# A change to a kernel

A Trainium2 kernel in raw Bass. Each change is traced through the code before it is run; then its result is given, and at the end why.

## The inputs

From the reference program:

~~~python
D_MODEL = 2048
BATCH = 1
SEQ = 256
DEPTH = 1
HEAD_DIM = 128
MIX_WIDTH = D_MODEL
DIFF_WIDTH = MIX_WIDTH // 4
DIL_WIDTH = MIX_WIDTH - DIFF_WIDTH
N_DIL_HEADS = DIL_WIDTH // HEAD_DIM
DIL_CONFIGS = ((128, 1), (512, 4), (2048, 16))
DIL_BLOCK = 64
DIFF_QK_DIM = 64
DIFF_V_DIM = 2 * DIFF_QK_DIM
N_DIFF_HEADS = DIFF_WIDTH // DIFF_V_DIM
DIFF_QK_WIDTH = N_DIFF_HEADS * 2 * DIFF_QK_DIM
IN_WIDTH = 3 * DIL_WIDTH + 2 * DIFF_QK_WIDTH + DIFF_WIDTH
Q_BLOCK = 128
ROPE_THETA = 500000.0
ROPE_FRACTION = 4
PEER_HEADS = 8
PEER_N_KEYS = 128
PEER_N_EXPERTS = PEER_N_KEYS * PEER_N_KEYS
PEER_KEY_DIM = 256
PEER_TOPK = 16
PEER_TOKEN_BLOCK = 64
LN_EPS = 1e-5
NEG_BIG = -1e30
DEEPNORM_ALPHA = (2.0 * DEPTH) ** 0.25
DEEPNORM_BETA = (8.0 * DEPTH) ** -0.25
kernel_name = "hybrid_dilated_diffattn_peer_encoder_layer"
_drawn_inputs = setup_inputs
def setup_inputs(seed: int = 0) -> dict:
    key = jax.random.key(seed)
    ks = jax.random.split(key, 20)
    f32 = jnp.float32
    def nrm(k, shape, scale):
        return jax.random.normal(k, shape, f32) * scale
    col_scale = jnp.concatenate([
        jnp.ones((2 * DIL_WIDTH,), f32), jnp.full((DIL_WIDTH,), DEEPNORM_BETA, f32),
        jnp.ones((2 * DIFF_QK_WIDTH,), f32), jnp.full((DIFF_WIDTH,), DEEPNORM_BETA, f32)])
    return {
        "x": nrm(ks[0], (BATCH, SEQ, D_MODEL), 1.0),
        "ln_emb_g": 1.0 + nrm(ks[1], (D_MODEL,), 0.02),
        "ln_emb_b": nrm(ks[2], (D_MODEL,), 0.02),
        "w_in": nrm(ks[3], (DEPTH, D_MODEL, IN_WIDTH), D_MODEL ** -0.5) * col_scale,
        "dil_norm_g": 1.0 + nrm(ks[4], (DEPTH, HEAD_DIM), 0.02),
        "lambda_q1": nrm(ks[5], (DEPTH, DIFF_QK_DIM), 0.1),
        "lambda_k1": nrm(ks[6], (DEPTH, DIFF_QK_DIM), 0.1),
        "lambda_q2": nrm(ks[7], (DEPTH, DIFF_QK_DIM), 0.1),
        "lambda_k2": nrm(ks[8], (DEPTH, DIFF_QK_DIM), 0.1),
        "subln_g": 1.0 + nrm(ks[9], (DEPTH, DIFF_V_DIM), 0.02),
        "w_out": nrm(ks[10], (DEPTH, MIX_WIDTH, D_MODEL), MIX_WIDTH ** -0.5 * DEEPNORM_BETA),
        "ln1_g": 1.0 + nrm(ks[11], (DEPTH, D_MODEL), 0.02),
        "ln1_b": nrm(ks[12], (DEPTH, D_MODEL), 0.02),
        "peer_w_query": nrm(ks[13], (DEPTH, D_MODEL, PEER_HEADS * PEER_KEY_DIM), D_MODEL ** -0.5),
        "peer_sub_keys": nrm(ks[14], (DEPTH, PEER_HEADS, 2, PEER_N_KEYS, PEER_KEY_DIM // 2), (PEER_KEY_DIM // 2) ** -0.5),
        "peer_u": nrm(ks[15], (DEPTH, PEER_N_EXPERTS, D_MODEL), D_MODEL ** -0.5),
        "peer_v": nrm(ks[16], (DEPTH, PEER_N_EXPERTS, D_MODEL), DEEPNORM_BETA),
        "ln2_g": 1.0 + nrm(ks[17], (DEPTH, D_MODEL), 0.02),
        "ln2_b": nrm(ks[18], (DEPTH, D_MODEL), 0.02),
    }
def setup_inputs(seed=0):
    import zlib
    import numpy as np
    out = dict(_drawn_inputs(seed))
    spreads = {}
    factors = {'lambda_q1': 8.0, 'subln_g': 3.18, 'ln2_g': 2.822, 'ln2_b': 2.841}
    for name, (base, spread) in spreads.items():
        noise = np.random.default_rng([zlib.crc32(name.encode()), seed]).standard_normal(out[name].shape)
        drawn = base * np.exp(spread * noise) if base else spread * noise
        out[name] = __import__('jax').numpy.asarray(drawn.astype(out[name].dtype))
    for name, factor in factors.items():
        out[name] = (out[name] * factor).astype(out[name].dtype)
    return out
~~~

## The kernel

This version passes the check below. Parts that the changes do not touch are left out, as marked.

~~~python
import math
from contextlib import ExitStack
import numpy as np
import concourse.bass as bass
from concourse import mybir
from concourse.alu_op_type import AluOpType as ALU
F32 = mybir.dt.float32
F32R = mybir.dt.float32r
BF16 = mybir.dt.bfloat16
U32 = mybir.dt.uint32
ACT = mybir.ActivationFunctionType
AX_X = mybir.AxisListType.X
ds = bass.ds
P = 128
D = 2048
S = 256
T = S // P
KT = D // P
# ... lines 19 to 33 left out
N_KEYS = 128
# ... lines 35 to 50 left out
def shape_constants():
# ... lines 52 to 63 left out
    for half in (HALF_DIL, HALF_DIFF):
        exponent = np.arange(0, 2 * half, 2, dtype=np.float32) / np.float32(2 * half)
# ... lines 66 to 73 left out
        self.sem, self.n = sem, 0
# ... lines 75 to 78 left out
def encoder_layer(nc, x, ln_emb_g, ln_emb_b, w_in, dil_norm_g, lambda_q1, lambda_k1, lambda_q2, lambda_k2,
# ... lines 80 to 92 left out
    def place(name, shape, dt, offset):
        return nc.alloc_sbuf_tensor_at(name, shape, dt, offset=offset)
# ... lines 95 to 114 left out
    KB = 1024
    HT0 = ONEHOT0 + 8 * KB
    assert at[0] <= HT0, at[0] - HT0
    ident = cst[:, C_ID:C_ID + P]
    R0 = HT0 + 32 * KB
    hT = place("hT", [P, KT, 2 * S], F32R, HT0)
    h = place("h", [P, T, D], F32, R0)
    w_raw = place("w_raw", [P, 4, CHUNK_KT, GROUP], F32, R0 + 16 * KB)
    w_hi = place("w_hi", [P, 2, CHUNK_KT, GROUP], F32R, R0 + 48 * KB)
    w_lo = place("w_lo", [P, 2, CHUNK_KT, GROUP], F32R, R0 + 64 * KB)
    ln_gb = place("ln_gb", [P, 2, D], F32, R0 + 80 * KB)
    g_row = place("g_row", [1, D], F32, R0 + 96 * KB)
    one_row = place("one_row", [1, P], F32, R0 + 112 * KB)
    proj = place("proj", [P, T, IN_WIDTH], F32, R0 + 96 * KB)
    qkT_half = [place("qkT_a", [P, 8, 2, S], F32, R0 + 80 * KB), place("qkT_b", [P, 8, 2, S], F32, R0 + 144 * KB)]
    mixed = place("mixed", [P, T, D], F32, HT0)
    scores = place("scores", [P, 2, T, S], F32, HT0 + 16 * KB)
    probs = place("probs", [P, 2, 2, T, S], F32, HT0 + 20 * KB)
    probsT = place("probsT", [P, 2, T, S], F32, HT0 + 28 * KB)
    rope_tmp = place("rope_tmp", [P, 2, 256], F32, R0 + 160 * KB)
    mixT = place("mixT", [P, KT, 2 * S], F32R, R0 + 48 * KB)
    wo_hi = place("wo_hi", [P, 2, CHUNK_KT, GROUP], F32R, R0 + 96 * KB)
    wo_lo = place("wo_lo", [P, 2, CHUNK_KT, GROUP], F32R, R0 + 120 * KB)
    query = place("query", [P, T, D], F32, R0 + 96 * KB)
    queryT = place("queryT", [P, KT, S], F32, R0 + 112 * KB)
    keys = place("keys", [P, 2 * PEER_HEADS, P], F32, R0 + 144 * KB)
    keysT = place("keysT", [P, 2 * PEER_HEADS, N_KEYS], F32, R0 + 152 * KB)
    UNITS = T * PEER_HEADS
    key_scores = place("key_scores", [P, UNITS, 2, N_KEYS], F32, R0 + 96 * KB)
    TK = R0 + 112 * KB
    unit_s = place("unit_s", [P, 2, N_KEYS], F32, TK)
# ... lines 146 to 154 left out
    pick_sums = place("pick_sums", [P, UNITS, TOPK], F32, TK + 9216)
    gate_e = place("gate_e", [P, UNITS, TOPK], F32, TK + 10240)
    gate_s = place("gate_s", [P, 2, UNITS], F32, TK + 11264)
    gates = place("gates", [P, N_KEYS, S], F32, R0)
    oh_first = place("oh_first", [P, 4, P], F32R, ONEHOT0)
    oh_gate = place("oh_gate", [P, 4, 2, P], F32R, ONEHOT0 + 2 * KB)
    oh_second = place("oh_second", [P, 4, P], BF16, ONEHOT0 + 6 * KB)
    gate_sum = place("gate_sum", [P, 2, P], F32, ONEHOT0 + 7 * KB)
    e_raw = place("e_raw", [P, 2, D], F32, R0 + 128 * KB)
    uT_hi = place("uT_hi", [P, 4, 4, P], F32R, R0 + 144 * KB)
    uT_lo = place("uT_lo", [P, 4, 4, P], F32R, R0 + 152 * KB)
# ... lines 166 to 176 stand in the diff
        if not (isinstance(n, int) and n == 0):
            eng.wait_ge(s, n)
    def broadcast_rows(v):
        return v.rearrange("o d -> (o d)").partition_broadcast(P)
    def f(ap):
        return ap.bitcast(F32)
    def quarter_stats(chain, src, q):
        for t in range(T):
            n = chain.step(nc.vector.bn_stats(stats[:, t, q, :], src[:, t, q * 512:(q + 1) * 512]))
        return n
# ... lines 187 to 195 left out
    def norm_quarter(dve, chain, buf, gb, q, normed):
        c = slice(q * 512, (q + 1) * 512)
        for t in range(T):
            n = chain.step(nc.vector.scalar_tensor_tensor(buf[:, t, c], buf[:, t, c], meanvar[:, t, 0:1],
                                                          gb[:, 0, c], ALU.subtract, ALU.mult))
# ... lines 201 to 206 left out
    def turn_pe(pe, src, normed, sem_turned, sem_lo):
        for j in range(KT // 2):
# ... lines 209 to 212 left out
            for t in range(T):
                for k in range(2):
                    kt = 2 * j + k
                    last = nc.tensor.transpose(turn_bank(j)[:, k * S + t * P:k * S + (t + 1) * P],
                                               src[:, t, kt * P:(kt + 1) * P], ident)
            last.then_inc(sem_turned, 1)
    def turn_act(act, dst, sem_turned, sem_hi, after={}):
        for j in range(KT // 2):
            act.wait_ge(sem_turned, j + 1)
            nc.scalar.copy(dst[:, 2 * j:2 * j + 2, 0:S], turn_bank(j).rearrange("p (k s) -> p k s", k=2)
# ... lines 223 to 225 left out
    def turn_dve(dve, dst, j, sem_hi, sem_lo):
        dve.wait_ge(sem_hi, j + 1)
        nc.vector.tensor_tensor(dst[:, 2 * j:2 * j + 2, S:2 * S], turn_bank(j).rearrange("p (k s) -> p k s", k=2),
                                f(dst[:, 2 * j:2 * j + 2, 0:S]), ALU.subtract).then_inc(sem_lo, 1)
# ... lines 230 to 238 left out
    class Stream:
# ... lines 240 to 247 left out
        def load(self, sp, g, c):
            sp.dma_start(w_raw[:, c, :, :].unsqueeze(2), self.w[:, c, :, ds(g, 1), :]).then_inc(self.loaded[c], 16)
# ... lines 250 to 252 left out
        def steps_of(self, eng, body):
            body(0, True, self.steps == 1)
            if self.steps > 2:
                with eng.Fori(1, self.steps - 1) as i:
                    body(i, False, False)
            if self.steps > 1:
                body(self.steps - 1, False, True)
        def sp(self, sp):
            def body(i, first, last):
                for u in range(1 if last else 2):
                    for c in range(CHUNKS):
                        sp.wait_ge(self.lo[c % 2], i * 4 + (2 * u + c // 2 + 1))
                        self.load(sp, i * 2 + (u + 1), c)
            self.steps_of(sp, body)
        def hi_part(self, c):
            return nc.scalar.copy(self.w_hi[:, c % 2, :, :], w_raw[:, c, :, :]).then_inc(self.hi[c % 2], 1)
        def lo_part(self, c, maker=nc.vector):
            s = c % 2
            return maker.tensor_tensor(self.w_lo[:, s, :, :], w_raw[:, c, :, :], f(self.w_hi[:, s, :, :]),
                                       ALU.subtract).then_inc(self.lo[s], 1)
# ... lines 273 to 275 left out
        def presplit_piece_act(self, act, c, k):
            if k == 0:
                act.wait_ge(self.loaded[c], 16)
            ins = nc.scalar.copy(self.w_hi[:, c, k, :], w_raw[:, c, k, :])
            if k == CHUNK_KT - 1:
                ins.then_inc(self.hi[c], 1)
        def presplit_piece_lo(self, eng, maker, c, k):
            if k == 0:
                eng.wait_ge(self.hi[c], 1)
            ins = maker.tensor_tensor(self.w_lo[:, c, k, :], w_raw[:, c, k, :], f(self.w_hi[:, c, k, :]), ALU.subtract)
# ... lines 286 to 290 left out
        def split_act(self, act, after_chunk):
            def body(i, first, last):
                for u in range(2):
                    for c in range(CHUNKS):
                        if not (first and u == 0 and c < 2):
                            act.wait_ge(self.loaded[c], i * 32 + 16 * (u + 1))
                            act.wait_ge(self.used[c % 2], i * 4 + (2 * u + c // 2))
                            self.hi_part(c)
                        after_chunk(i, first, last, u, c)
            self.steps_of(act, body)
        def split_dve(self, dve, after_chunk):
            def body(i, first, last):
                for u in range(2):
                    for c in range(CHUNKS):
                        if not (first and u == 0 and c < 2):
                            dve.wait_ge(self.hi[c % 2], i * 4 + (2 * u + c // 2 + 1))
                            self.lo_part(c)
                        after_chunk(i, first, last, u, c)
            self.steps_of(dve, body)
        def read_after(self, eng, read):
            def after_chunk(i, first, last, u, c):
                if c == 1 and not (first and u == 0):
# ... lines 313 to 315 left out
                if last and u == 1 and c == CHUNKS - 1:
# ... lines 317 to 319 left out
        def pe(self, pe, actT, after_chunk=lambda i, first, last, u, c: None):
            def body(i, first, last):
                for u in range(2):
                    for c in range(CHUNKS):
                        s = c % 2
                        pe.wait_ge(self.lo[s], i * 4 + (2 * u + c // 2 + 1))
                        if c == 0 and not first:
                            pe.wait_ge(self.read_out[u], i)
                        for k in range(CHUNK_KT):
                            kt = c * CHUNK_KT + k
                            for t in range(T):
                                hi, lo = (actT[:, kt, b + t * P:b + (t + 1) * P] for b in (0, S))
                                o = self.acc[:, u, t, :]
                                nc.tensor.matmul(o, hi, self.w_hi[:, s, k, :], start=(kt == 0), stop=False)
                                nc.tensor.matmul(o, hi, self.w_lo[:, s, k, :], start=False, stop=False)
                                mm = nc.tensor.matmul(o, lo, self.w_hi[:, s, k, :], start=False,
                                                      stop=(kt == KT - 1))
                        mm.then_inc(self.used[s], 1)
                        after_chunk(i, first, last, u, c)
            self.steps_of(pe, body)
# ... lines 340 to 343 left out
    out_stream = Stream("w_out", w_out, D // GROUP, stream_acc, wo_hi, wo_lo)
    query_stream = Stream("w_query", w_query, D // GROUP, stream_acc, w_hi, w_lo)
# ... lines 346 to 354 left out
    with nc.Block() as block:
        @block.sync
        def _(sp):
            sp.dma_start(g_row[:], ln_emb_g.rearrange("(o d) -> o d", o=1)).then_inc(s_lng, 16)
            for q in range(4):
                c = slice(q * 512, (q + 1) * 512)
# ... lines 361 to 370 left out
        def _(pool):
# ... lines 372 to 378 left out
        def _(dve):
# ... lines 380 to 395 left out
        def _(act):
            for q in range(4):
                act.wait_ge(s_gm, q + 1)
                nc.scalar.copy(ln_gb[:, 0, q * 512:(q + 1) * 512], stream_acc[:, q // 2, q % 2, :]).then_inc(s_g1, 1)
# ... lines 400 to 402 left out
        def _(pe):
# ... lines 404 to 413 left out
    with nc.Block() as block:
        @block.sync
        def _(sp):
# ... lines 417 to 420 left out
        def _(act):
            read = in_stream.read_after(act, lambda g, acc: nc.scalar.copy(proj[:, :, ds(g * GROUP, GROUP)], acc))
            def copy_heads(k):
                for hd in range(4 * k, 4 * k + 4):
                    act.wait_ge(s_qt, hd + 1)
                    nc.scalar.copy(qkT_half[hd // 8][:, hd % 8, :, :],
                                   turn_bank(hd).rearrange("p (a s) -> p a s", a=2)).then_inc(s_qe, 1)
            def after_chunk(i, first, last, u, c):
                if last and u == 1 and c >= 1:
                    copy_heads(c - 1)
                if last and u == 1 and c == 3:
                    copy_heads(3)
                read(i, first, last, u, c)
# ... lines 434 to 437 left out
        def _(dve):
            def rope(t, col, heads, width, half, tab):
                v = proj[:, t, col:col + heads * width].rearrange("p (a w) -> p a w", w=width)
                x1, x2 = v[:, :, 0:half], v[:, :, half:2 * half]
                base = C_ROPE - C_KEPT + t * ROPE_W + tab
                cos = att_cst[:, base:base + half].unsqueeze(1).broadcast_to([P, heads, half])
                sin = att_cst[:, base + half:base + 2 * half].unsqueeze(1).broadcast_to([P, heads, half])
                x1_sin, x2_sin = (rope_tmp[:, j, 0:heads * half].rearrange("p (a w) -> p a w", w=half)
# ... lines 446 to 452 left out
                chain.step(nc.vector.tensor_tensor(x1, x1, x2_sin, ALU.subtract))
                n = chain.step(nc.vector.tensor_tensor(x2, x2, x1_sin, ALU.add))
                dve.wait_ge(chain.sem, n)
            def after_chunk(i, first, last, u, c):
                if first and u == 0 and c == 0:
                    dve.wait_ge(s_lame, 1)
                    n = chain.step(nc.vector.tensor_tensor(lams[:, 4:5], lams[:, 3:4], lams[:, 2:3], ALU.subtract))
                    dve.wait_ge(chain.sem, n)
                    chain.step(nc.vector.tensor_scalar(lams[:, 5:6], lams[:, 4:5], LAM_INIT, None, ALU.subtract))
                if not (last and u == 0 and c < 3):
# ... lines 463 to 476 left out
        def _(pe):
            def after_chunk(i, first, last, u, c):
                k = head_set(u, c) if last else None
# ... lines 480 to 514 left out
    with nc.Block() as block:
        @block.sync
        def _(sp):
            out_stream.prefetch(sp)
        @block.vector
        def _(dve):
# ... lines 521 to 557 left out
            def outputs(u):
# ... lines 559 to 563 left out
                else:
                    nc.vector.tensor_tensor(o, i, rden[:, u, 0:2].unsqueeze(2).broadcast_to([P, T, DH]),
# ... lines 566 to 573 left out
            def mix_lo(u):
                dve.wait_ge(s_mh, u + 1)
                nc.vector.scalar_tensor_tensor(mixT[:, u, S:2 * S], mix_bank(u), mix_gain(u),
                                               f(mixT[:, u, 0:S]), ALU.mult, ALU.subtract).then_inc(s_ml, 1)
# ... lines 578 to 587 left out
        def _(pool):
            for u in range(HEADS):
# ... lines 590 to 596 left out
                nc.gpsimd.tensor_tensor(v, v, rms[:, u, :].unsqueeze(2).broadcast_to([P, T, DH]), ALU.mult
# ... lines 598 to 601 left out
        def _(act):
# ... lines 603 to 616 left out
            def copy_turned(u):
# ... lines 618 to 620 left out
                nc.scalar.copy(probsT[:, u % 2, :, :], turn_ps[:, u % 2, :].rearrange("p (k q) -> p k q", k=T)
# ... lines 622 to 635 left out
        def _(pe):
            def score(u):
# ... lines 638 to 646 left out
                else:
                    for m in range(2):
                        r = slice(m * DIFF_DQ, (m + 1) * DIFF_DQ)
# ... lines 650 to 697 left out
    with nc.Block() as block:
        @block.sync
        def _(sp):
# ... lines 701 to 710 left out
        def _(pool):
# ... lines 712 to 715 left out
        def _(act):
            out_stream.split_act(act, lambda *a: None)
            for j in range(4):
                act.wait_ge(s_kt, j + 1)
                nc.scalar.copy(keysT[:, 4 * j:4 * j + 4, :], turn_bank(j).rearrange("p (a n) -> p a n", a=4)
# ... lines 721 to 727 left out
        def _(dve):
            residual = out_stream.read_after(dve, lambda g, acc: nc.vector.scalar_tensor_tensor(
                h[:, :, ds(g * GROUP, GROUP)], h[:, :, ds(g * GROUP, GROUP)], ALPHA, acc, ALU.mult, ALU.add))
            stats_at = [0]
            def after_chunk(i, first, last, u, c):
                residual(i, first, last, u, c)
                g = 2 * i + u
                for q in ([g - 1] if c == 1 and g >= 1 else []) + ([g] if last and u == 1 and c == CHUNKS - 1 else []):
# ... lines 736 to 742 left out
        def _(pe):
            out_stream.pe(pe, mixT)
            pe.wait_ge(s_keys, 16)
            for j in range(4):
                for k in range(4):
                    ins = nc.tensor.transpose(turn_bank(j)[:, k * P:(k + 1) * P], keys[:, 4 * j + k, :], ident)
                ins.then_inc(s_kt, 1)
            pe.wait_ge(s_kte, 4)
            turn_pe(pe, h, s_n4, s_t4, s_l4)
    if blocks < 5:
        return
    s_qt5, s_qe5, s_ks = (sem("choice_" + n) for n in ("q_turned", "q_copied", "scores"))
    u_rows = peer_u.rearrange("(a b) d -> a b d", b=N_KEYS)
    v_rows = peer_v.rearrange("(a b) d -> a b d", b=N_KEYS)
    s_kse = [sem(f"choice_scores_copied{a}") for a in range(2)]
    u_loaded = [sem(f"u_loaded{s}") for s in range(2)]
    with nc.Block() as block:
        @block.sync
        def _(sp):
            query_stream.sp(sp)
            for s in range(2):
                sp.dma_start(e_raw[:, s, :], u_rows[:, s, :]).then_inc(u_loaded[s], 16)
            sp.wait_ge(s_spill, 16)
        def copy_scores(eng, copy, j):
            eng.wait_ge(s_ks, j + 1)
            copy(key_scores[:, 2 * j:2 * j + 2, :, :], spare_ps[:, j % 2, :].rearrange(
                "p (u c n) -> p u c n", u=2, c=2)).then_inc(s_kse[j % 2], 1)
        @block.scalar
        def _(act):
            read = query_stream.read_after(act, lambda g, acc: nc.scalar.copy(query[:, :, ds(g * GROUP, GROUP)], acc))
            def copy_query(g):
                for a in range(2):
                    act.wait_ge(s_qt5, 2 * g + a + 1)
                    nc.scalar.copy(queryT[:, 4 * g + 2 * a:4 * g + 2 * a + 2, :],
                                   turn_ps[:, a, :].rearrange("p (k s) -> p k s", k=2)).then_inc(s_qe5, 1)
            def after_chunk(i, first, last, u, c):
                read(i, first, last, u, c)
# ... lines 780 to 784 left out
            for j in range(0, 8, 2):
                copy_scores(act, nc.scalar.copy, j)
        @block.vector
        def _(dve):
# ... lines 789 to 792 left out
        def _(pe):
# ... lines 794 to 804 left out
            def after_chunk(i, first, last, u, c):
# ... lines 806 to 822 left out
    STEPS = N_KEYS // 2
    PREP = UNITS
    GATE0 = PREP + 1
    GATE_STEPS = S // 8
    GATE1 = GATE0 + GATE_STEPS
    up_turned = [sem(f"u_turned{s}") for s in range(4)]
    up_hi = [sem(f"u_hi{s}") for s in range(4)]
    up_lo = [sem(f"u_lo{s}") for s in range(4)]
    up_used = [sem(f"u_used{s}") for s in range(4)]
    h2_out = [sem(f"score_lo_copied{a}") for a in range(2)]
# ... lines 833 to 846 stand in the diff
    def token(i, k):
        return i * 8 + (k - 8 * GATE0)
    def pair(i, b):
        return i * 4 + (b - 4 * GATE0)
    def wait_past(eng, s, n):
        if not (isinstance(n, int) and n < 1):
            eng.wait_ge(s, n)
    def made(a):
        return spare_ps[:, a, :].rearrange("p (t h n) -> p t h n", t=2, h=2)
    def expert_steps(eng, body):
# ... lines 857 to 859 left out
        body(PREP, TURN)
        body(GATE0, GATE_FIRST)
        with eng.Fori(GATE0 + 1, GATE1) as i:
            body(i, GATES)
        body(GATE1, GATE_AFTER)
        with eng.Fori(GATE1 + 1, STEPS - 1) as i:
            body(i, PLAIN)
        body(STEPS - 1, LAST)
    with nc.Block() as block:
        @block.sync
        def _(sp):
            def body(i, kind):
                for a in range(2):
                    sp.wait_ge(up_turned[3], i * 2 + (a + 1))
                    if kind == LAST:
                        sp.dma_start(e_raw[:, a, :], v_rows[:, a, :]).then_inc(v_loaded[a], 16)
                    else:
                        sp.dma_start(e_raw[:, a, :].unsqueeze(1), u_rows[:, ds(i * 2 + (2 + a), 1), :]
                                     ).then_inc(u_loaded[a], 16)
            expert_steps(sp, body)
        @block.gpsimd
        def _(pool):
            nc.gpsimd.memset(gates[:, 2 * GATE0:96, :], 1.0).then_inc(s_ones, 1)
            def key_numbers(i):
                pool.wait_ge(eq_made, i + 1)
                nc.gpsimd.tensor_tensor(pick_eq[:], pick_eq[:], top_if[:].unsqueeze(2).broadcast_to(
                    [P, 2, TOPK, TOPK]), ALU.mult).then_inc(numbers_out, 1)
            key_numbers(0)
            with pool.Fori(1, UNITS) as i:
                key_numbers(i)
            pool.wait_ge(s_pkt, T)
            nc.gpsimd.memset(gates[:, 96:N_KEYS, :], 1.0).then_inc(s_ones, 1)
        @block.tensor
        def _(pe):
            def turn(i, k):
                s, a = k % 4, (k // 4) % 2
                if s == 0:
                    pe.wait_ge(u_loaded[a], i * 16 + 16 * (k // 8 + 1))
                wait_used(pe, up_lo[s], i * 2 + k // 4)
                for j in range(4):
                    c = (4 * s + j) * P
                    ins = nc.tensor.transpose(tq[:, s, j * P:(j + 1) * P], e_raw[:, a, c:c + P], ident)
                ins.then_inc(up_turned[s], 1)
            def score(i, k):
                s, a = k % 4, k // 4
                pe.wait_ge(up_lo[s], i * 2 + (k // 4 + 1))
                if s == 0:
                    wait_used(pe, h_sum[a], i)
                for j in range(4):
                    kt = 4 * s + j
                    nc.tensor.matmul(turn_ps[:, a, :], uT_hi[:, s, j, :], hT[:, kt, :],
# ... lines 911 to 932 left out
            def body(i, kind):
                for k in range(8):
                    if not (kind == LAST and k >= 6):
                        turn(i, k + 2)
                    score(i, k)
                    if kind == TURN and k == 4:
                        turn_picks()
                    if kind in (GATE_FIRST, GATES):
                        gate_matrix(i, k)
            expert_steps(pe, body)
        @block.scalar
        def _(act):
            def finish(i, a, first):
                act.wait_ge(up_used[3], i * 2 + (a + 1))
                if not first:
                    act.wait_ge(h_sum[1 - a], i + a)
                nc.scalar.copy(act_tmp[:, a, :], turn_ps[:, a, S:2 * S]).then_inc(h2_out[a], 1)
            def gelu(i, a, gated):
# ... lines 951 to 954 left out
                else:
                    nc.scalar.activation(gates[:, ds(i * 2 + a, 1), :], src.unsqueeze(1), ACT.Gelu
                                         ).then_inc(h_gelu[a], 1)
            def copy_unit(i):
                nc.scalar.copy(unit_s[:].unsqueeze(1), key_scores[:, ds(i, 1), :, :]).then_inc(unit_in, 1)
            def scale(i, k):
                act.wait_ge(oh_ready, token(i, k) + 1)
                for part in range(2):
                    ins = nc.scalar.activation(oh_gate[:, k % 4, part, :], oh_second[:, k % 4, :], ACT.Copy,
                                               scale=f(pickT[:, 2 + part, ds(token(i, k), 1)]))
                ins.then_inc(oh_scaled, 1)
            def copy_lo(i, b):
                act.wait_ge(g_made, pair(i, b) * 2 + 2)
                wait_past(act, g_mult, pair(i, b))
                nc.scalar.copy(gate_sum[:], made(b % 2)[:, :, 1, :]).then_inc(g_lo_out, 1)
            def body(i, kind):
                if kind in (FIRST, PICKS):
                    wait_used(act, up_lo[0], i * 2)
                    copy_unit(i)
                for k in range(8):
                    s = k % 4
                    act.wait_ge(up_turned[s], i * 2 + (k // 4 + 1))
                    wait_used(act, up_used[s], i * 2 + k // 4)
                    nc.scalar.copy(uT_hi[:, s, :, :], tq[:, s, :].rearrange("p (j n) -> p j n", j=4)
                                   ).then_inc(up_hi[s], 1)
                    if kind == GATE_FIRST and k == 1:
                        act.wait_ge(s_prep, 3)
                    if k == 0 and kind in (GATES, GATE_AFTER):
                        scale(i - 1, 7)
                    if k >= 1 and kind in (GATE_FIRST, GATES):
                        scale(i, k - 1)
                    if k in (0, 2) and kind in (GATES, GATE_AFTER):
                        copy_lo(i - 1, 2 + k // 2)
                    if k in (4, 6) and kind in (GATE_FIRST, GATES):
                        copy_lo(i, k // 2 - 2)
                    if k == 2 and kind != FIRST:
                        finish(i - 1, 1, False)
                    if k == 3 and kind != FIRST:
                        gelu(i - 1, 1, kind >= GATES)
                    if k == 6:
                        finish(i, 0, kind == FIRST)
                    if k == 7:
                        gelu(i, 0, kind >= GATE_FIRST)
                    if kind == TURN and k == 0:
                        act.wait_ge(s_ge, 1)
                        nc.scalar.activation(gate_e[:], gate_e[:], ACT.Exp).then_inc(s_gs, 1)
                    if kind == TURN and k == 7:
                        for t in range(T):
                            act.wait_ge(s_pkt, t + 1)
                            nc.scalar.copy(pickT[:, 0:3, t * P:(t + 1) * P], spare_ps[:, t, 0:3 * P].rearrange(
                                "p (a k) -> p a k", a=3)).then_inc(s_pke, 1)
# ... lines 1006 to 1014 stand in the diff
        def _(dve):
            def add(i, a):
                dve.wait_ge(h2_out[a], i + 1)
                nc.vector.tensor_tensor(act_tmp[:, a, :], turn_ps[:, a, 0:S], act_tmp[:, a, :], ALU.add
                                        ).then_inc(h_sum[a], 1)
            def gate(i, a):
                dve.wait_ge(h_gelu[a], i + 1)
                g = gates[:, ds(i * 2 + a, 1), :]
                nc.vector.tensor_tensor(g, g, act_tmp[:, a, :].unsqueeze(1), ALU.mult).then_inc(h_gated, 1)
            def one_hots(i, k):
                wait_past(dve, g_made, token(i, k) - 3)
                nc.vector.tensor_scalar(oh_first[:, k % 4, :], count_row, f(pickT[:, 0, ds(token(i, k), 1)]), None,
                                        ALU.is_equal)
                nc.vector.tensor_scalar(oh_second[:, k % 4, :], count_row, f(pickT[:, 1, ds(token(i, k), 1)]), None,
# ... lines 1029 to 1032 left out
            def multiply_in(i, b):
                dve.wait_ge(g_sum, pair(i, b) + 1)
                g = gates[:, :, ds(i * 8 + (2 * b - 8 * GATE0), 2)].rearrange("p n t -> p t n")
                nc.vector.tensor_tensor(g, g, gate_sum[:], ALU.mult).then_inc(g_mult, 1)
            def picks(i, k):
# ... lines 1038 to 1058 left out
                elif k == 3:
                    nc.vector.tensor_tensor(cand[:], tv[:, 0, :].unsqueeze(2).broadcast_to([P, TOPK, TOPK]),
                                                 tv[:, 1, :].unsqueeze(1).broadcast_to([P, TOPK, TOPK]), ALU.add)
# ... lines 1062 to 1079 left out
                elif k == 7:
                    dve.drain()
                    nc.vector.tensor_tensor(
                        pick_eq[:], cst[:, C_IOTA16:C_IOTA16 + TOPK].unsqueeze(1).unsqueeze(1).broadcast_to(
                            [P, 2, TOPK, TOPK]),
                        pick_ijf[:].unsqueeze(3).broadcast_to([P, 2, TOPK, TOPK]), ALU.is_equal).then_inc(eq_made, 1)
                    nc.vector.tensor_copy(pick_sums[:, ds(i, 1), :], pick_v[:].unsqueeze(1))
                    dve.drain()
            def sum_numbers(i):
                nc.vector.tensor_reduce(pick[:, 0:2, ds(i, 1), :], pick_eq[:].unsqueeze(2), AX_X, ALU.add)
                dve.drain()
            def softmax(k):
                if k == 0:
                    nc.vector.tensor_tensor(gate_e[:], pick_sums[:], pick_sums[:, :, 0:1].broadcast_to(
                        [P, UNITS, TOPK]), ALU.subtract).then_inc(s_ge, 1)
                if k == 2:
# ... lines 1096 to 1100 left out
                    nc.vector.tensor_tensor(pick[:, 2, :, :], gate_e[:], gate_s[:, 1, :].unsqueeze(2).broadcast_to(
                        [P, UNITS, TOPK]), ALU.mult).then_inc(s_pick, 1)
            def body(i, kind):
                for k in range(8):
# ... lines 1105 to 1110 left out
                    nc.vector.tensor_tensor(uT_lo[:, s, :, :], tq[:, s, :].rearrange("p (j n) -> p j n", j=4),
                                            f(uT_hi[:, s, :, :]), ALU.subtract).then_inc(up_lo[s], 1)
# ... lines 1113 to 1118 left out
                    if kind == GATE_FIRST and k == 0:
                        dve.wait_ge(s_pke, T)
                        nc.vector.tensor_tensor(
                            pickT[:, 3, :].rearrange("p (t n) -> p t n", t=T), spare_ps[:, :, 2 * P:3 * P],
                            f(pickT[:, 2, :]).rearrange("p (t n) -> p t n", t=T), ALU.subtract).then_inc(s_prep, 1)
# ... lines 1124 to 1154 left out
                    gate(i, 1)
            expert_steps(dve, body)
    if blocks < 8:
        return
    s_h1in, s_gb8, s_var8, s_root8, s_shift, s_unit, s_gain, s_done = (sem("ln2_" + n) for n in (
        "h1_in", "gb_in", "var", "root", "shift", "unit", "gain", "stored"))
    s_n8 = [sem(f"ln2_normed{t}") for t in range(T)]
    s_y0 = sem("y_of_first_tokens")
    def y_bank(t, q):
        if q < 2:
            return stream_acc[:, q, t, :]
# ... lines 1166 to 1173 stand in the diff
            body(i, False, False)
        body(STEPS - 1, False, True)
# ... lines 1176 to 1191 stand in the diff
                for t in range(T):
                    sp.wait_ge(s_n8[t], q + 1)
                    sp.dma_start(out_v[:, t, q * 512:(q + 1) * 512], final[:, t, q * 512:(q + 1) * 512]
                                 ).then_inc(s_done, 16)
            sp.wait_ge(s_done, 16 * 4 * T)
        @block.gpsimd
        def _(pool):
            def inverse_root(t):
                pool.wait_ge(s_var8, t + 1)
                nc.gpsimd.tensor_tensor(rstd[:, t, 1:2], rstd[:, t, 0:1], mhalf[:, 0:1], ALU.pow).then_inc(s_root8, 1)
            inverse_root(0)
            pool.wait_ge(s_gb8, 32)
            for q in range(4):
                c = slice(q * 512, (q + 1) * 512)
                pool.wait_ge(s_unit, q + 1)
                nc.gpsimd.tensor_tensor(final[:, 0, c], final[:, 0, c], ln2_gb[:, 0, c], ALU.mult).then_inc(s_gain, 1)
                if q == 1:
                    inverse_root(1)
                if q < 3:
                    pool.wait_ge(s_gain, q + 1)
                    nc.gpsimd.tensor_tensor(final[:, 0, c], final[:, 0, c], ln2_gb[:, 1, c], ALU.add
                                            ).then_inc(s_n8[0], 1)
        @block.scalar
# ... lines 1215 to 1225 stand in the diff
                c = slice(q * 512, (q + 1) * 512)
                nc.scalar.activation(final[:, 0, c], final[:, 0, c], ACT.Identity, bias=rstd[:, 0, 0:1],
                                     scale=rstd[:, 0, 1:2]).then_inc(s_unit, 1)
        @block.vector
# ... lines 1230 to 1249 stand in the diff
                                                                  ALU.mult, ALU.add))
                    if q >= 1:
                        dve.wait_ge(chain.sem, n - (1 if q == 1 else 2))
                        p = slice((q - 1) * 512, q * 512)
                        n = chain.step(nc.vector.bn_stats(stats[:, t, q - 1, :], final[:, t, p]))
                    if t == 1 and q == 0:
                        dve.wait_ge(s_root8, 1)
                        nc.vector.tensor_scalar(rstd[:, 0, 0:1], rstd[:, 0, 1:2], meanvar[:, 0, 0:1], -1.0,
                                                ALU.mult, ALU.mult).then_inc(s_shift, 1)
                dve.wait_ge(chain.sem, n)
# ... lines 1260 to 1263 left out
            last = None
            for q in range(5):
                if q < 4:
                    c = slice(q * 512, (q + 1) * 512)
                    n = chain.step(nc.vector.scalar_tensor_tensor(
                        final[:, 1, c], final[:, 1, c], meanvar[:, 1, 0:1], ln2_gb[:, 0, c],
                        ALU.subtract, ALU.mult))
                if q == 1:
                    dve.wait_ge(s_root8, 2)
                if q >= 1:
                    dve.wait_ge(chain.sem, last)
                    c = slice((q - 1) * 512, q * 512)
# ... lines 1276 to 1281 left out
                last = n
        @block.tensor
        def _(pe):
            def hi_v_hi(s, t, start):
                for q in range(4):
                    nc.tensor.matmul(y_bank(t, q), a_hi[:, s, t * P:(t + 1) * P], v_hi[:, s, q * 512:(q + 1) * 512],
                                     start=start, stop=False)
            def hi_v_lo(s, t, stop=False):
                for q in range(4):
                    ins = nc.tensor.matmul(y_bank(t, q), a_hi[:, s, t * P:(t + 1) * P],
                                           v_lo[:, s, q * 512:(q + 1) * 512], start=False, stop=stop)
                return ins
            def lo_v_hi(s, t, stop=False):
                for q in range(4):
                    ins = nc.tensor.matmul(y_bank(t, q), a_lo[:, s, t * P:(t + 1) * P],
# ... lines 1297 to 1312 stand in the diff
                    s = a % 2
                    if first and a == 0:
                        for t in range(T):
                            ins = as_parts_come(i, a, t, True, False)
                    else:
                        wait_tile(i, a)
                        for t in range(T):
# ... lines 1320 to 1332 stand in the diff
_INS = ["x", "ln_emb_g", "ln_emb_b", "w_in", "dil_norm_g", "lambda_q1", "lambda_k1", "lambda_q2", "lambda_k2",
        "subln_g", "w_out", "ln1_g", "ln1_b", "peer_w_query", "peer_sub_keys", "peer_u", "peer_v", "ln2_g", "ln2_b"]
_LAYERED = {"w_in", "w_out", "peer_w_query", "peer_sub_keys", "peer_u", "peer_v"}
def kernel(**inputs):
    import concourse.bacc as _bacc
    from concourse.bass_utils import run_bass_kernel_spmd as _run
    nc = _bacc.Bacc("TRN2", target_bir_lowering=False, num_devices=1)
    arrays, args = {}, []
    for name in _INS:
        a = np.ascontiguousarray(inputs[name])
# ... lines 1343 to 1352 left out
    args.append(nc.dram_tensor("h1_spill", (S, D), F32, kind="Internal").ap())
    args.append(nc.dram_tensor("out_0_dram", (1, S, D), F32, kind="ExternalOutput").ap())
# ... lines 1355 to 1357 left out
~~~

## The check

Each version is built for the chip and then run in the instruction-level simulator with its race detector on. The run must end, and the outputs must be finite and agree with the reference within bounds. A version can fail by a data race, a semaphore race, a deadlock, NaN or inf, wrong values, a read of memory that it has not written, or a refusal by the build. The simulator fills memory that was never written with NaN and refuses most reads of bytes that still belong to an earlier tile. The race detector takes semaphore waits and drains, with what follows from them, as order. Queue order serves between TensorE's matmuls and transposes, except in the row-tile case below; on another engine it does not order a compute instruction's write after an earlier compute instruction's read, whatever the distance. It also counts as data races, when nothing orders them, two engines on one PSUM bank and 32-partition quadrant, reads included; two matmuls from different row tiles of one tiling mode into one bank and quadrant; and two Pool instructions in which different Q7 cores both read or both write the same 16 partitions, the cores being counted from each operand's start partition. A wait on an engine's compute instruction covers its earlier compute instructions. Most reads of SBUF or PSUM bytes last written under another tensor's name are refused, padding included.

## Change 1, to the kernel above

~~~diff
--- before.py
+++ after.py
@@ -166,11 +166,12 @@
     act_tmp = place("act_tmp", [P, 2, S], F32, R0 + 160 * KB)
     v_hi = place("v_hi", [P, 2, D], F32R, HT0)
     v_lo = place("v_lo", [P, 2, D], F32R, HT0 + 16 * KB)
-    h1 = place("h1", [P, T, D], F32, R0 + 144 * KB)
+    v_raw = place("v_raw", [P, 4, D], F32, R0 + 128 * KB)
     a_hi = place("a_hi", [P, 2, S], F32R, R0 + 160 * KB)
     a_lo = place("a_lo", [P, 2, S], F32R, ONEHOT0)
     final = place("final", [P, T, D], F32, R0)
     ln2_gb = place("ln2_gb", [P, 2, D], F32, R0 + 16 * KB)
+    h1 = place("h1", [P, T, D], F32, R0 + 32 * KB)
     sem = nc.alloc_semaphore
     chain = Chain(sem("vector_chain"))
     def wait_used(eng, s, n):
@@ -833,14 +834,13 @@
     h_sum = [sem(f"score_summed{a}") for a in range(2)]
     h_gelu = [sem(f"score_gelu{a}") for a in range(2)]
     h_gated = sem("score_gated")
-    v_loaded = [sem(f"v_loaded{s}") for s in range(2)]
+    v_loaded = [sem(f"v_loaded{s}") for s in range(4)]
     unit_in, eq_made, numbers_out = (sem("pick_" + n) for n in ("unit_in", "positions", "numbers"))
     s_prep, s_ge, s_gs, s_pick, s_pkt, s_pke, s_ones = (sem("pick_" + n) for n in (
         "gate_chain", "exps_in", "exps", "done", "turned", "copied", "ones"))
     oh_ready, oh_scaled, g_made = (sem("token_" + n) for n in ("onehots", "scaled", "gates_made"))
     g_lo_out, g_sum, g_mult = (sem("pair_" + n) for n in ("lo_copied", "summed", "multiplied"))
-    s_vhi, s_vlo, s_ahi, s_alo, s_vused = ([sem(f"{n}{s}") for s in range(2)] for n in (
-        "v_hi", "v_lo", "a_hi", "a_lo", "v_used"))
+    s_vhi, s_vlo, s_ahi, s_alo, s_vused = (sem(n) for n in ("v_hi", "v_lo", "a_hi", "a_lo", "v_used"))
     tq = stream_acc[:].rearrange("p a t n -> p (a t) n")
     count_row = cst[:, C_IOTA:C_IOTA + P]
     FIRST, PICKS, TURN, GATE_FIRST, GATES, GATE_AFTER, PLAIN, LAST = range(8)
@@ -1006,9 +1006,9 @@
                 if kind == LAST:
                     finish(i, 1, False)
                     act.wait_ge(h_gated, 2 * (STEPS - GATE0) - 1)
-                    nc.scalar.copy(a_hi[:, 0, :], gates[:, 0, :]).then_inc(s_ahi[0], 1)
+                    nc.scalar.copy(a_hi[:, 0, :], gates[:, 0, :]).then_inc(s_ahi, 1)
                     act.wait_ge(v_loaded[0], 16)
-                    nc.scalar.copy(v_hi[:, 0, :], e_raw[:, 0, :]).then_inc(s_vhi[0], 1)
+                    nc.scalar.copy(v_hi[:, 0, :], e_raw[:, 0, :]).then_inc(s_vhi, 1)
                     gelu(i, 1, True)
             expert_steps(act, body)
         @block.vector
@@ -1166,8 +1166,6 @@
         return (turn_ps if q == 2 else spare_ps)[:, t, :]
     PER_STEP = 4
     STEPS = N_KEYS // PER_STEP
-    def uses(i, a):
-        return i * (PER_STEP // 2) + a // 2
     def steps_of(eng, body):
         body(0, True, False)
         with eng.Fori(1, STEPS - 1) as i:
@@ -1176,16 +1174,16 @@
     with nc.Block() as block:
         @block.sync
         def _(sp):
+            for a in (2, 3):
+                sp.dma_start(v_raw[:, a, :].unsqueeze(1), v_rows[:, ds(a, 1), :]).then_inc(v_loaded[a], 16)
+            def body(i, first, last):
+                if not last:
+                    for a in range(PER_STEP):
+                        sp.wait_ge(s_vlo, i * PER_STEP + (a + 1))
+                        sp.dma_start(v_raw[:, a, :].unsqueeze(1), v_rows[:, ds(i * PER_STEP + (PER_STEP + a), 1), :]
+                                     ).then_inc(v_loaded[a], 16)
+            steps_of(sp, body)
             sp.dma_start(h1[:], spill_v).then_inc(s_h1in, 16)
-            def body(i, first, last):
-                for a in range(PER_STEP - 2 if last else PER_STEP):
-                    s = a % 2
-                    sp.wait_ge(s_vlo[s], uses(i, a) + 1)
-                    sp.dma_start(e_raw[:, s, :].unsqueeze(1), v_rows[:, ds(i * PER_STEP + (2 + a), 1), :]
-                                 ).then_inc(v_loaded[s], 16)
-            steps_of(sp, body)
-            for s in range(2):
-                sp.wait_ge(s_vlo[s], N_KEYS // 2)
             for j, v in enumerate((ln2_g, ln2_b)):
                 sp.dma_start(ln2_gb[:, j, :], broadcast_rows(v)).then_inc(s_gb8, 16)
             for q in range(4):
@@ -1215,11 +1213,11 @@
         def _(act):
             def body(i, first, last):
                 for a in range(1 if first else 0, PER_STEP):
-                    s = a % 2
-                    act.wait_ge(v_loaded[s], uses(i, a) * 16 + 16)
-                    wait_used(act, s_vused[s], uses(i, a))
-                    nc.scalar.copy(a_hi[:, s, :].unsqueeze(1), gates[:, ds(i * PER_STEP + a, 1), :]).then_inc(s_ahi[s], 1)
-                    nc.scalar.copy(v_hi[:, s, :], e_raw[:, s, :]).then_inc(s_vhi[s], 1)
+                    s, n = a % 2, i * PER_STEP + a
+                    act.wait_ge(v_loaded[a], i * 16 + 16)
+                    wait_past(act, s_vused, n - 1)
+                    nc.scalar.copy(a_hi[:, s, :].unsqueeze(1), gates[:, ds(n, 1), :]).then_inc(s_ahi, 1)
+                    nc.scalar.copy(v_hi[:, s, :], v_raw[:, a, :]).then_inc(s_vhi, 1)
             steps_of(act, body)
             act.wait_ge(s_shift, 1)
             for q in range(4):
@@ -1230,20 +1228,20 @@
         def _(dve):
             def body(i, first, last):
                 for a in range(PER_STEP):
-                    s = a % 2
-                    dve.wait_ge(s_ahi[s], uses(i, a) + 1)
-                    nc.vector.tensor_tensor(a_lo[:, s, :].unsqueeze(1), gates[:, ds(i * PER_STEP + a, 1), :],
-                                            f(a_hi[:, s, :]).unsqueeze(1), ALU.subtract).then_inc(s_alo[s], 1)
-                    dve.wait_ge(s_vhi[s], uses(i, a) + 1)
-                    nc.vector.tensor_tensor(v_lo[:, s, :], e_raw[:, s, :], f(v_hi[:, s, :]), ALU.subtract
-                                            ).then_inc(s_vlo[s], 1)
+                    s, n = a % 2, i * PER_STEP + a
+                    dve.wait_ge(s_ahi, n + 1)
+                    nc.vector.tensor_tensor(a_lo[:, s, :].unsqueeze(1), gates[:, ds(n, 1), :],
+                                            f(a_hi[:, s, :]).unsqueeze(1), ALU.subtract).then_inc(s_alo, 1)
+                    dve.wait_ge(s_vhi, n + 1)
+                    nc.vector.tensor_tensor(v_lo[:, s, :], v_raw[:, a, :], f(v_hi[:, s, :]), ALU.subtract
+                                            ).then_inc(s_vlo, 1)
             steps_of(dve, body)
             dve.wait_ge(s_h1in, 16)
             for t in range(T):
                 if t == 0:
                     dve.wait_ge(s_y0, 1)
                 else:
-                    dve.wait_ge(s_vused[1], N_KEYS // 2)
+                    dve.wait_ge(s_vused, N_KEYS)
                 for q in range(4):
                     c = slice(q * 512, (q + 1) * 512)
                     n = chain.step(nc.vector.scalar_tensor_tensor(final[:, t, c], h1[:, t, c], ALPHA, y_bank(t, q),
@@ -1297,16 +1295,16 @@
                                            v_hi[:, s, q * 512:(q + 1) * 512], start=False, stop=stop)
                 return ins
             def wait_tile(i, a):
-                pe.wait_ge(s_vlo[a % 2], uses(i, a) + 1)
-                pe.wait_ge(s_alo[a % 2], uses(i, a) + 1)
+                pe.wait_ge(s_vlo, i * PER_STEP + (a + 1))
+                pe.wait_ge(s_alo, i * PER_STEP + (a + 1))
             def as_parts_come(i, a, t, start, stop):
-                s = a % 2
-                pe.wait_ge(s_ahi[s], uses(i, a) + 1)
-                pe.wait_ge(s_vhi[s], uses(i, a) + 1)
+                s, n = a % 2, i * PER_STEP + a
+                pe.wait_ge(s_ahi, n + 1)
+                pe.wait_ge(s_vhi, n + 1)
                 hi_v_hi(s, t, start)
-                pe.wait_ge(s_alo[s], uses(i, a) + 1)
+                pe.wait_ge(s_alo, n + 1)
                 lo_v_hi(s, t)
-                pe.wait_ge(s_vlo[s], uses(i, a) + 1)
+                pe.wait_ge(s_vlo, n + 1)
                 return hi_v_lo(s, t, stop)
             def body(i, first, last):
                 for a in range(PER_STEP - 2 if last else PER_STEP):
@@ -1320,13 +1318,13 @@
                             hi_v_hi(s, t, False)
                             hi_v_lo(s, t)
                             ins = lo_v_hi(s, t)
-                    ins.then_inc(s_vused[s], 1)
+                    ins.then_inc(s_vused, 1)
                 if last:
                     for t in range(T):
                         for a in (PER_STEP - 2, PER_STEP - 1):
                             ins = as_parts_come(i, a, t, False, a == PER_STEP - 1)
                             if t == 1:
-                                ins.then_inc(s_vused[a % 2], 1)
+                                ins.then_inc(s_vused, 1)
                         if t == 0:
                             ins.then_inc(s_y0, 1)
             steps_of(pe, body)
~~~

### Trace

**Step 1. The hunks.**
- Hunk 1: new `v_raw` [P,4,D] F32 at R0+128 KB; `h1` moves from R0+144 KB to R0+32 KB.
- Hunk 2: `v_loaded` grows to four semaphores; `s_vhi`, `s_vlo`, `s_ahi`, `s_alo`, `s_vused` become single semaphores.
- Hunk 3: in the expert block's LAST step, ScalarE increments the single `s_ahi` and `s_vhi`; it still reads `e_raw[:, 0, :]`.
- Hunk 4: `uses` is removed.
- Hunk 5: the last block's SP queue loads rows 2 and 3 into `v_raw` slots 2 and 3, then loads four slots a step; the `h1` load moves behind the loop; the two waits `s_vlo[s] >= N_KEYS // 2` are removed.
- Hunk 6: ScalarE waits on `v_loaded[a]` and `s_vused >= n - 1`, and reads `v_raw[:, a, :]`.
- Hunk 7: VectorE waits on counts n+1, reads `v_raw[:, a, :]`, and waits `s_vused >= N_KEYS` for t = 1.
- Hunks 8 and 9: TensorE waits and increments on the single semaphores.

**Step 2. Placement.** A slot is 2048 × 4 B = 8 KB, so `v_raw` spans R0+128 KB to R0+160 KB and ends where `a_hi` begins. Slots 0 and 1 lie on the bytes of `e_raw` (R0+128 KB to R0+144 KB). Slots 2 and 3 lie on `uT_hi` and `uT_lo`, the range the old `h1` took at the start of this block. The new `h1` is 16 KB, R0+32 KB to R0+48 KB, inside `gates` [P,128,256] F32, where each row takes 1 KB: rows 32 to 47. The highest address does not grow.

**Step 3. Who writes `v_raw` slots 0 and 1 before their first read?** The expert block's SP body is unchanged: at `kind == LAST` it runs `sp.dma_start(e_raw[:, a, :], v_rows[:, a, :]).then_inc(v_loaded[a], 16)` for a = 0, 1. Rows 0 and 1 therefore land under the name `e_raw`. In the last block the writes under the name `v_raw` are:
- the opening loads, `for a in (2, 3)`, slots 2 and 3 only;
- the loop loads, each behind `sp.wait_ge(s_vlo, i * PER_STEP + (a + 1))`.

The first write of `v_raw[:, 0, :]` (i = 0, a = 0, row 4) waits for `s_vlo >= 1`. That increment comes from `tensor_tensor(v_lo[:, s, :], v_raw[:, a, :], f(v_hi[:, s, :]), ALU.subtract)` at i = 0, a = 0, which itself reads `v_raw[:, 0, :]`. Its waits, `s_ahi >= 1` and `s_vhi >= 1`, are already met by hunk 3. So the read of slot 0 always precedes any write of slot 0 under that name.

Slot 1 behaves alike. ScalarE starts at a = 1, finds `v_loaded[1]` at 16 from the `e_raw` load, skips `wait_past` (n − 1 = 0), and runs `nc.scalar.copy(v_hi[:, s, :], v_raw[:, a, :])` on slot 1. The first `v_raw` write of slot 1 waits for `s_vlo >= 2`, which follows this copy. The bytes hold the right row, but they were last written as `e_raw`, and the check refuses most reads of bytes last written under another tensor's name, this copy's included. This occurs on every schedule, within the first instructions of the block.

**Step 4. Can each `v_loaded` wait be met by one DMA only?** Trip 0: slots 0 and 1 stand at 16 from the previous block, slots 2 and 3 reach 16 from the opening loads; the wait is 16. Trip 1 waits 32 on each, given by SP's i = 0 loads of rows 4 to 7. Trip 15 waits 256. Trip 31 waits 512, given by SP's i = 30 loads of rows 124 to 127. The Trainium skill, "DMA: Bandwidth & Descriptors", warns that two DMAs in flight on one semaphore can fill each other's count. Here the load of row n+4 waits `s_vlo >= n + 1`, which follows `s_vhi >= n + 1`, which follows ScalarE's wait on the load of row n. One DMA per semaphore is in flight at a time.

**Step 5. Does a reload overwrite a slot still being read?** The readers of row n are the ScalarE copy and the VectorE subtract. `s_vlo >= n + 1` is the subtract's own increment, and the subtract waited on the copy's `s_vhi`. Both readers are done before the DMA issues.

**Step 6. Reuse of `a_hi`, `v_hi`, `a_lo`, `v_lo`.** Row n takes slot n % 2, last used by row n−2. TensorE increments `s_vused` once per row, so row n−2 is finished at count n−1, which is what `wait_past(act, s_vused, n - 1)` asks: n = 2 waits 1, n = 64 waits 63. In the last step rows 124 and 125 bring the count to 125 and 126; ScalarE's rows 126 and 127 wait 125 and 126. The increments 127 and 128 come at t = 1, and 128 equals `N_KEYS`. No cycle forms. VectorE's writes of `a_lo` and `v_lo` follow ScalarE increments made after that wait, which also covers TensorE's read of `v_lo`, since the increment sits on the row's last matmul. Each single semaphore has one incrementing engine; the Trainium skill, "PSUM — Partial Sum Buffer", states strict FIFO queues for ScalarE and VectorE and program-order completion for matmuls, so each count names one instruction.

**Step 7. The moved `h1` load and the removed waits.** SP's last wait on `s_vlo` is now at i = 30, a = 3: `s_vlo >= 124`. The removed waits meant all 128 rows. After the loop come `h1` onto `gates` rows 32 to 47 and `ln2_gb` (R0+16 KB to R0+32 KB) onto rows 16 to 31. Are readers of those rows still active? VectorE's `a_lo` subtract of row 47 precedes the instruction that makes `s_vlo` 124, and a wait on an engine's compute instruction covers its earlier compute instructions. ScalarE's copy of row 47 is covered through `s_vhi >= 124`. Rows 124 to 127 lie at R0+124 KB and above, untouched by either load. `h1` is read only after `dve.wait_ge(s_h1in, 16)`, under its own name. This suspicion closes on `s_vlo >= 124`.

**Step 8. Opening loads and build.** Slots 2 and 3 are written at block start over `uT_hi` and `uT_lo`, whose last readers are in the previous block. The printed lines do not say what orders blocks. The DMA operands are F32 to F32 on SP, with no cast, and `ds(a, 1)` with `unsqueeze(1)` gives [128,1,2048] on both sides. In `wait_past`, `n - 1` is an int on the first and last trips and a loop expression otherwise; the expert block already passes it `token(i, k) - 3`, of the same form. No illegal operand appears in the printed lines.

**Step 9. Weighing.** The counts agree on the first, middle and last trips, the reloads are ordered, and the `h1` and `ln2_gb` loads are covered. The one fault found is step 3: VectorE's read of `v_raw[:, 0, :]` and ScalarE's read of `v_raw[:, 1, :]` touch bytes last written as `e_raw`, with no earlier write under the new name possible. It is certain on every schedule and comes at the start of the last block. The version is expected to build and then be refused in the simulator for reading bytes that belong to another tensor.

Verdict before the run: it reads memory that it has not written, or goes out of bounds (chance of passing: 4 in 100).

### Result

The version read memory that it had not written, or went out of bounds.

~~~text
RuntimeError: Attempt to read data for sbuf tensor v_raw_116 (id: 73) accessed memory that's potentially conflicting with
  - e_raw_110 (line 94, 
~~~

## Trying a fix

Step 3 found this fault: the message's `v_raw_116` is the tensor read and `e_raw_110` the conflicting owner; its text is cut after `line 94`. The two LAST loads must write `v_raw`, and ScalarE's row 0 copy in LAST must read that name too.

~~~diff
--- before.py
+++ after.py
@@ -873,5 +873,5 @@
                     sp.wait_ge(up_turned[3], i * 2 + (a + 1))
                     if kind == LAST:
-                        sp.dma_start(e_raw[:, a, :], v_rows[:, a, :]).then_inc(v_loaded[a], 16)
+                        sp.dma_start(v_raw[:, a, :], v_rows[:, a, :]).then_inc(v_loaded[a], 16)
                     else:
                         sp.dma_start(e_raw[:, a, :].unsqueeze(1), u_rows[:, ds(i * 2 + (2 + a), 1), :]
@@ -1009,5 +1009,5 @@
                     nc.scalar.copy(a_hi[:, 0, :], gates[:, 0, :]).then_inc(s_ahi, 1)
                     act.wait_ge(v_loaded[0], 16)
-                    nc.scalar.copy(v_hi[:, 0, :], e_raw[:, 0, :]).then_inc(s_vhi, 1)
+                    nc.scalar.copy(v_hi[:, 0, :], v_raw[:, 0, :]).then_inc(s_vhi, 1)
                     gelu(i, 1, True)
             expert_steps(act, body)
~~~

Both early rows now land in the same bytes under the name that every reader uses. The wait on `up_turned[3]` still puts each load after the transposes of its own `e_raw` slot; slot 1 keeps its old name while slot 0 changes. Addresses, counts and space stay equal. The remaining risk is a fault later in the last block that the refusal hid, such as the `h1` load over `gates`, though its count of 124 holds. Chance of passing: 92 in 100.

The patched version passed the check.

The pass confirms that the refusal came from the name alone, and no second fault showed, though the patched version was not run on a chip. The two renames tested together move no byte and no wait, so they quiet the check while the program does the same as before. They add no order and give up nothing of the change: the four slots, the single semaphores and the late `h1` load all stay.

## Why change 1 failed

The rule is the check's own: most reads of bytes last written under another tensor's name are refused, even where the addresses agree. Before the change, the loads of rows 0 and 1 in the LAST step and all their readers named `e_raw`, so the block boundary did not matter.

Only the checker objects: by the code, those bytes hold rows 0 and 1, and both reads follow `v_loaded` reaching 16 (chip not run).

The trace in hindsight. Step 3 decided it. Step 8 left open the ordering between blocks that protects the opening loads over `uT_hi` and `uT_lo`, and rested on a likeness to existing code for `wait_past` with `n - 1`. The first result settles the build doubt, since the failure came in the simulator. The patched version leaves the last block as the change made it, so the check accepts the opening loads, the single semaphores and the moved `h1` load there, in line with steps 4 to 7. Which of the two reads was refused first stays open.

To carry over. When a change places a new tensor over an existing buffer and moves the reads to the new name, check for every slot that the last write before each read is under that name, including prefetches issued in an earlier block that the diff leaves untouched.
